# A change to a kernel

A Trainium2 kernel in raw Bass. Each change is traced through the code before it is run; then its result is given, and at the end why.

## The inputs

From the reference program:

~~~python
D_MODEL = 1024
BATCH = 1
SEQ = 256
DEPTH = 2
DEC_BATCH = 8
DEC_SEQ = 8
PAST_LEN = 1024
PAGE_SIZE = 128
N_A_LAYERS = DEPTH // 2
N_B_LAYERS = DEPTH - N_A_LAYERS
H_A = 8
DK_A = D_MODEL // (2 * H_A)
DV_A = D_MODEL // H_A
QK_W = H_A * DK_A
V_W = H_A * DV_A
IN_A_W = 2 * QK_W + 2 * V_W + 2 * H_A
CHUNK = 64
H_B = 8
HD_B = D_MODEL // H_B
QB_W = H_B * HD_B
BLOCK = 256
TOPK = 3
Q_BLOCK = 64
D_FF = 4 * D_MODEL
ALPHA = (2.0 * DEPTH) ** 0.25
BETA = (8.0 * DEPTH) ** -0.25
LN_EPS = 1e-5
F32 = jnp.float32
kernel_name = "yoco_mlstm_moba_decoder_step"
_drawn_inputs = setup_inputs
def setup_inputs(seed: int = 0) -> dict:
    key = jax.random.key(seed)
    ks = jax.random.split(key, 20)
    nrm = jax.random.normal
    n_pages = PAST_LEN // PAGE_SIZE
    n_used = DEC_BATCH * n_pages
    n_pool = (5 * n_used + 3) // 4
    page_table = jax.random.permutation(ks[0], n_pool)[:n_used].reshape(DEC_BATCH, n_pages).astype(jnp.int32)
    x_prompt = nrm(ks[1], (BATCH, SEQ, D_MODEL), F32)
    x_sample = nrm(ks[2], (DEC_BATCH, DEC_SEQ, D_MODEL), F32)
    state_C = 0.5 * nrm(ks[3], (N_A_LAYERS, DEC_BATCH, H_A, DK_A, DV_A), F32)
    state_n = nrm(ks[4], (N_A_LAYERS, DEC_BATCH, H_A, DK_A), F32)
    state_m = nrm(ks[5], (N_A_LAYERS, DEC_BATCH, H_A), F32)
    cache_k = nrm(ks[6], (n_pool, PAGE_SIZE, H_B, HD_B), F32)
    cache_v = nrm(ks[7], (n_pool, PAGE_SIZE, H_B, HD_B), F32)
    in_scale = jnp.concatenate([jnp.ones((2 * QK_W,), F32), jnp.full((V_W,), BETA, F32),
                                jnp.ones((V_W + 2 * H_A,), F32)]) * (D_MODEL ** -0.5)
    w_in_a = nrm(ks[8], (N_A_LAYERS, D_MODEL, IN_A_W), F32) * in_scale
    b_gate_a = jnp.concatenate([0.1 * nrm(ks[9], (N_A_LAYERS, H_A), F32),
                                3.0 + jax.random.uniform(ks[10], (N_A_LAYERS, H_A), F32, 0.0, 3.0)], axis=-1)
    w_out_a = nrm(ks[11], (N_A_LAYERS, V_W, D_MODEL), F32) * (V_W ** -0.5 * BETA)
    w_q_b = nrm(ks[12], (N_B_LAYERS, D_MODEL, QB_W), F32) * (D_MODEL ** -0.5)
    w_out_b = nrm(ks[13], (N_B_LAYERS, QB_W, D_MODEL), F32) * (QB_W ** -0.5 * BETA)
    kv_scale = jnp.concatenate([jnp.ones((QB_W,), F32), jnp.full((QB_W,), BETA, F32)]) * (D_MODEL ** -0.5)
    w_kv = nrm(ks[14], (D_MODEL, 2 * QB_W), F32) * kv_scale
    w_up = nrm(ks[15], (DEPTH, D_MODEL, D_FF), F32) * (D_MODEL ** -0.5)
    w_down = nrm(ks[16], (DEPTH, D_FF, D_MODEL), F32) * (D_FF ** -0.5 * BETA)
    ln_g = 1.0 + 0.02 * nrm(ks[17], (DEPTH, 2, D_MODEL), F32)
    ln_b = 0.02 * nrm(ks[18], (DEPTH, 2, D_MODEL), F32)
    return {"x_prompt": x_prompt, "x_sample": x_sample, "state_C": state_C, "state_n": state_n,
            "state_m": state_m, "cache_k": cache_k, "cache_v": cache_v, "page_table": page_table,
            "w_in_a": w_in_a, "b_gate_a": b_gate_a, "w_out_a": w_out_a, "w_q_b": w_q_b,
            "w_out_b": w_out_b, "w_kv": w_kv, "w_up": w_up, "w_down": w_down,
            "ln_g": ln_g, "ln_b": ln_b}
def setup_inputs(seed=0):
    import zlib
    import numpy as np
    out = dict(_drawn_inputs(seed))
    spreads = {}
    factors = {}
    for name, (base, spread) in spreads.items():
        noise = np.random.default_rng([zlib.crc32(name.encode()), seed]).standard_normal(out[name].shape)
        drawn = base * np.exp(spread * noise) if base else spread * noise
        out[name] = jnp.asarray(drawn.astype(out[name].dtype))
    for name, factor in factors.items():
        out[name] = (out[name] * factor).astype(out[name].dtype)
    return out
~~~

## The kernel

This version passes the check below. Parts that the changes do not touch are left out, as marked.

~~~python
import numpy as np
import concourse.bass as bass
from concourse import mybir
from contextlib import ExitStack
F32 = mybir.dt.float32
F32R = mybir.dt.float32r
I32 = mybir.dt.int32
ALU = mybir.AluOpType
ACT = mybir.ActivationFunctionType
AX = mybir.AxisListType
DM = 1024
NC8 = DM // 128
TP, TS = 256, 64
T = TP + TS
RING = 8
NB, LS = 8, 8
H = 8
DK = 64
PAGES = 8
PG = 128
NPG = NB * PAGES
# ... lines 22 to 25 left out
Q_QK, Q_O, Q_V, Q_WOA, Q_MLP0, Q_WQ, Q_WK, Q_WV, Q_WOB, Q_MLP1, N_QUADS = 0, 1, 2, 3, 4, 12, 13, 14, 15, 16, 24
ACT_QUADS = [Q_QK, Q_O, Q_V, Q_WQ, Q_WK, Q_WV]
SUM_QUADS = [Q_WOA, Q_MLP0 + 7, Q_WOB, Q_MLP1 + 7]
MLP_ORDER = [("u", 0), ("u", 1), ("d", 0), ("u", 2), ("d", 1), ("u", 3), ("d", 2), ("d", 3)]
# ... lines 30 to 35 stand in the diff
SLOPES = [2.0 ** -(h + 1) for h in range(H)]
def constants():
    p = np.arange(128)
    ident = np.eye(128, dtype=np.float32)
# ... lines 40 to 82 left out
        self.eng, self.sem, self.n, self.shift = eng, sem, 0, 0
# ... lines 84 to 92 left out
    before = sum(1 for x in range(q) if (x in ACT_QUADS) == mine and x not in SUM_QUADS)
    return (0 if mine else 1), 8 * before + t % 8 + 1
def build(nc, x_prompt, x_sample, state_C, state_n, state_m, cache_k, cache_v, page_table,
# ... lines 96 to 99 left out
    with ctx:
        at = [nc.sbuf_base + (-nc.sbuf_base) % 64]
        top = nc.sbuf_usable_end
        def put(name, shape, dt=F32, where=at):
            size = 4 * int(np.prod(shape[1:]))
            t = nc.alloc_sbuf_tensor_at(name, shape, dt, offset=where[0])
            where[0] += size + (-size) % 32
            assert where[0] <= top, (name, where[0], top)
            return t
        raw2_at = at[0] + 2 * 8192
        RBUF = [u % 2 if 4 * Q_WK <= u < 4 * Q_WV + 4 else u % 4 for u in range(4 * N_QUADS)]
# ... lines 111 to 117 stand in the diff
        XH = put("x_hi", [128, NC8, TW], F32R)
        XL = put("x_lo", [128, NC8, TW], F32R)
        qk_at = [at[0]]
        hh_at = at[0]
        HH = [put("h_hi0", [128, NC8, T], F32R)]
        og_at = [at[0]]
# ... lines 124 to 127 left out
        xs_at = [at[0]]
        VT = put("v_tok", [128, 3, H, 129])
        XS = put("x_tok", [128, 3, DM], F32, xs_at)
        FR = [put(f"fm{i}", [128, T]) for i in range(2)]
        fs_at = at[0]
# ... lines 133 to 137 left out
        ident, ones, bmask = base[:, 0:128], base[:, 128:256], base[:, 256:264]
# ... lines 139 to 161 left out
        WGL = put("wg_lo", [128, 8, 128], F32R, ewk)
# ... lines 163 to 192 left out
        nout = put("n_out", [8, 512], F32, a)
        b_ = [phase]
        KT = [put(f"k_turned{i}", [128, H, 256], F32, b_) for i in range(2)]
# ... lines 196 to 202 stand in the diff
        tmp = put("ln_tmp", [128, T], F32, lt_at)
        h1_at = [phase]
        HH.append(put("h_hi1", [128, NC8, T], F32R, h1_at))
        HL.append(put("h_lo1", [128, NC8, T], F32R, h1_at))
        pr = [b_[0]]
        L = [put(f"logits{i}", [128, 2, PAGES * PG], F32, b_) for i in range(2)]
# ... lines 209 to 211 left out
        on_at, ko_at = [b_[0] - 8192], [b_[0] - 8192]
        ON = [put(f"o_rows{i}", [128, 4, 2, 128], F32, on_at) for i in range(2)]
        KO = [put(f"turned{i}", [128, 3, 128], F32, ko_at) for i in range(2)]
        gb_at, fin_at = [on_at[0] - 8192], [b_[0]]
        gbR = put("gain_bias_rows", [128, 2, DM], F32, gb_at)
# ... lines 217 to 220 left out
        XG = put("x_sample_gained", [128, NC8, TS], F32, fin_at)
        ms = put("y_mean_std", [64, 2], F32, fin_at)
        msT = put("y_mean_std_rows", [2, 64], F32, fin_at)
# ... lines 224 to 229 stand in the diff
        sm = put("soft_small", [128, 2, 56], F32, b_)
        rs = put("ln_rstd", [128, T], F32, b_)
        nmu = put("ln_neg_mu", [128, T], F32, b_)
        QZ.append(put("q_padded1", [128, H, 4, 32], F32, b_))
        PTo.append(put("own_turned1", [64, 2, 128], F32, b_))
        UK = [put(f"kvq{i}", [128, T], F32, b_) for i in range(2)]
        at_at, yt_at = [xh_at], [xh_at]
        Yt = put("y_tok", [128, 3, DM], F32, yt_at)
        YZ = [put(f"y_rest{i}", [128, DM], F32, yt_at) for i in range(2)]
# ... lines 239 to 242 left out
        def sem(name):
            return ctx.enter_context(nc.semaphore(name))
        s_raw = [sem(f"raw_loaded{i}") for i in range(RAW)]
        s_hi, s_lo, s_mm = sem("w_hi_split"), sem("w_lo_split"), sem("tile_done")
# ... lines 247 to 284 left out
            sem(n) for n in ("gain_bias_hi", "gain_bias_cols", "ln_factors", "kvq_scaled", "n_summed", "ln_alpha")]
        s_tp, s_tc, s_tv = sem("turn_done"), sem("turn_copied"), sem("v_turn_copied")
# ... lines 287 to 293 stand in the diff
            sem(n) for n in ("q_padded_done", "pair_scored", "own_scored", "own_read", "scores_read", "softmax_bias",
                             "exp_done")]
# ... lines 296 to 302 left out
        SCORE_BANK = (4, 7, 5, 6)
        OWN_BANK, TURN_BANK = (1, 0), ((2, 3, 0, 2), (2, 1, 3, 0))
# ... lines 305 to 355 left out
        def _(sp):
            def load_unit(u):
                if RPREV[u] >= 0:
                    sp.wait_ge(s_lo, 2 * RPREV[u] + 2)
                sp.dma_start(raw[RBUF[u]][:, :, :], wsrc(u)).then_inc(s_raw[RBUF[u]], 16)
            sp.dma_start(base[:, :], c_base).then_inc(s_base, 16)
            for i in range(4):
                c = slice(256 * i, 256 * i + 256)
                sp.dma_start(XS[:, 0:2, c], x_prompt[0][:, c].rearrange("(t p) c -> p t c", p=128)).then_inc(s_x[i], 16)
            load_unit(0)
            sp.dma_start(m0, state_m[0].rearrange("b h -> h b"), allow_slow_non_contiguous=True).then_inc(s_m0, 16)
            sp.dma_start(bg[0:8, :], b_gate_a[0:1, 0:8].rearrange("a h -> h a"), allow_slow_non_contiguous=True).then_inc(s_m0, 16)
            sp.dma_start(bg[32:40, :], b_gate_a[0:1, 8:16].rearrange("a h -> h a"), allow_slow_non_contiguous=True).then_inc(s_m0, 16)
            load_unit(1)
            sp.dma_start(cml[:, :], c_mlstm).then_inc(s_ml, 16)
            sp.dma_start(sel[:, :], c_sel).then_inc(s_ml, 16)
            load_unit(2)
            load_unit(3)
            sp.dma_start(lnN[0:32, :], ln_g.rearrange("l w (c p) -> (l w c) p", p=128)).then_inc(s_ln, 16)
            sp.dma_start(lnN[32:64, :], ln_b.rearrange("l w (c p) -> (l w c) p", p=128)).then_inc(s_ln, 16)
            sp.dma_start(n0[:, :], state_n[0].rearrange("b h k -> b (h k)")).then_inc(s_n0, 16)
            sp.dma_start(table[:, :], page_table.rearrange("b p -> (b p)").unsqueeze(0)).then_inc(s_tab, 16)
# ... lines 378 to 383 left out
            sp.wait_ge(s_mt, 1)
            sp.dma_start(row_scratch[:, :], R[2][:, :]).then_inc(s_mbw, 16)
            load_unit(7)
            sp.wait_ge(s_mbw, 16)
            for h in range(H):
                sp.dma_start(MB[h][:, :], row_scratch[h:h + 1, :].to_broadcast([128, T])).then_inc(s_mb, 16)
            for u in range(8, 4 * Q_WQ + 4):
                load_unit(u)
            sp.wait_ge(s_co, 16 * 8)
            sp.wait_ge(s_po, 16 * 4)
            sp.dma_start(cat[:, :], c_attn).then_inc(s_at, 16)
            sp.wait_ge(s_tab, 16)
# ... lines 396 to 405 stand in the diff
            load_unit(4 * Q_WK)
            load_unit(4 * Q_WK + 1)
            sp.wait_ge(s_mm, 8 * Q_WQ)
            pages(0, 4)
# ... lines 410 to 429 stand in the diff
            sp.wait_ge(s_xl, 32)
            sp.wait_ge(s_ot, 4)
            for i, row in ((0, ln_g), (1, ln_b)):
                sp.dma_start(gbR[:, i, :], row[1, 1:2, :].to_broadcast([128, DM])).then_inc(s_gbr, 16)
                sp.dma_start(gb2[i:i + 1, :], row[1, 1:2, :]).then_inc(s_gbr, 16)
            for u in range(4 * Q_MLP1 + 16, NT // 2):
                load_unit(u)
            sp.wait_ge(s_yf, 1)
            sp.dma_start(y_prompt[0, 0:128, :], Yt[:, 0, :]).then_inc(s_yp, 16)
            for i in range(2):
                sp.wait_ge(s_yf, i + 2)
                c = slice(512 * i, 512 * i + 512)
                sp.dma_start(y_prompt[0, 128:256, c], Yt[:, 1, c]).then_inc(s_yp, 16)
            sp.wait_ge(s_yp, 16 * 3)
        @block.tensor
        def _(pe):
            mm = nc.tensor.matmul
            def dense(t, hi, lo, chunk_ready=None, width=T, bank_free=None):
# ... lines 448 to 452 left out
                pe.wait_ge(s_lo, t + 1)
                out = dense_bank(t)[:, 0:width]
# ... lines 455 to 463 stand in the diff
                if l == 0:
                    pe.wait_ge(s_cadd, 6)
                dense(t, XH, XL, lambda k: (s_xl, (8, 16, 32)[l] + k + 1), TW)
                ln_stats(l)
            def turn3(bank, src):
                nc.tensor.transpose(bank[:, 0:128], src[:, 0:128], ident)
                nc.tensor.transpose(bank[:, 128:256], src[:, 128:256], ident)
                return nc.tensor.transpose(bank[0:64, 256:384], src[:, 256:320], ident)
            def gates(k):
# ... lines 473 to 475 left out
                mm(ps[5][:, 0:T], WGH[:, k, :], XH[:, k, 0:T], start=(k == 0), stop=False)
                mm(ps[5][:, 0:T], WGH[:, k, :], XL[:, k, 0:T], start=False, stop=False)
                last = mm(ps[5][:, 0:T], WGL[:, k, :], XH[:, k, 0:T], start=False, stop=(k == 7))
                if k == 7:
                    last.then_inc(s_gp, 1)
# ... lines 481 to 484 left out
            for n in range(8):
# ... lines 486 to 497 left out
                nc.tensor.transpose(bank[:, 256:320], XS[0:64, 2, c], ident[0:64, 0:64]).then_inc(s_xt, 1)
# ... lines 499 to 505 left out
            pe.wait_ge(s_lo, 1)
            for k in range(8):
                last = mm(out, WL[0][:, k, :], XH[:, k, 0:T], start=False, stop=(k == 7))
            last.then_inc(s_mm, 1)
# ... lines 510 to 515 left out
            for j in range(4):
                last = nc.tensor.transpose(ps[7][:, 352 + 8 * j:360 + 8 * j], n0[:, 128 * j:128 * j + 128],
                                           ident[0:8, 0:8])
            pe.wait_ge(s_ln, 32)
            nc.tensor.transpose(ps[4][:, 0:64], lnN[:, :], ident[0:64, 0:64]).then_inc(s_lnt, 1)
# ... lines 521 to 529 left out
            for j in range(4):
                s = sel[:, j * 128:(j + 1) * 128]
                mm(ps[7][:, 64 + 64 * j:128 + 64 * j], s, atr[:, :], start=True, stop=True)
                last = mm(ps[7][:, 320 + 8 * j:328 + 8 * j], s, ael, start=True, stop=True)
            last.then_inc(s_colp, 1)
            def state_times_q():
# ... lines 536 to 538 left out
                for j in range(4):
                    for bb in range(4):
                        for h2 in range(2):
                            for half in range(2):
                                b, row, c = 4 * half + bb, 64 * h2 + 32 * half, 129 * (j % 2)
                                last = mm(cq_bank(h2, j // 2)[row:row + 32, c:c + 129],
                                          aqZ[64 * h2:64 * h2 + 64, j, b, :], C0[64 * h2:64 * h2 + 64, j, b, :],
                                          start=(j % 2 == 0 and bb == 0), stop=True, skip_group_check=True)
                last.then_inc(s_cq, 1)
# ... lines 548 to 552 left out
            def scores(h):
# ... lines 554 to 557 left out
                for s0, w, t0, n, c in ((0, 128, 0, 256, 0), (128, 128, 128, 128, 256), (256, 64, 256, 64, 384)):
                    for h2 in range(2):
                        r = slice(64 * h2, 64 * h2 + 64)
                        last = mm(ps[2 + h2][0:w, c:c + n], kT[r, h // 2, s0:s0 + w], qT[r, h // 2, t0:t0 + n],
                                  start=True, stop=True)
                last.then_inc(s_sp, 1)
# ... lines 564 to 583 left out
            def turned_back(h):
# ... lines 585 to 590 left out
                nc.tensor.transpose(ps[5][:, 256:320], HN[h % 2][r, 2, :], ident[r, r]).then_inc(s_bk, 1)
# ... lines 592 to 603 left out
            def state_step(n):
# ... lines 605 to 610 left out
                if 2 <= n < 6:
# ... lines 612 to 615 left out
                    for half in range(2):
# ... lines 617 to 619 left out
                        for c in range(4):
                            h, k0 = 2 * j + c // 2, 128 * j + 32 * c
                            last = mm(c_bank(j, half)[32 * c:32 * c + 32, :], wsK[rows, 2, k0:k0 + 32],
                                      Vm[rows, h, :, :].rearrange("p b v -> p (b v)"), start=True, stop=True,
                                      skip_group_check=True)
                        last.then_inc(s_cp, 1)
# ... lines 626 to 638 left out
            def prompt_state():
# ... lines 640 to 647 left out
                mm(ps[5][32:40, :], bmask[0:64, :], wsK[0:64, 2, :], start=True, stop=True).then_inc(s_np, 1)
            def ln_stats(l):
# ... lines 650 to 653 left out
                mm(ps[2][:, 0:T], ones, X[:, 7, :], start=False, stop=True).then_inc(s_lnp, 1)
                pe.wait_ge(s_sqd, 8 * l + 8)
                mm(ps[3][:, 0:T], ones, FS[1][:, :], start=False, stop=True).then_inc(s_lnp, 1)
            def eps_turned():
                pe.wait_ge(s_evr, 1)
                for i, w in ((0, 128), (1, 128), (2, 64)):
                    last = nc.tensor.transpose(ps[2][0:w, 8 * i:8 * i + 8], ev[0:8, 128 * i:128 * i + w],
                                               ident[0:8, 0:8])
                last.then_inc(s_evt, 1)
# ... lines 663 to 678 left out
            def y_sample_centred():
                pe.wait_ge(s_msd, 1)
                pe.wait_ge(s_ty, 8)
                nc.tensor.transpose(ps[2][0:2, 0:64], ms[:, :], ident[0:64, 0:64]).then_inc(s_mst, 1)
# ... lines 683 to 707 left out
            def p_scores(h):
# ... lines 709 to 711 left out
                mm(ps[2][:, 128:384], QA[:, h, 128:256], KA[:, h, 0:256], start=True, stop=True).then_inc(s_pS, 1)
            def p_turn(h):
# ... lines 714 to 719 left out
                nc.tensor.transpose(ps[3][:, 256:384], pl[:, 256:384], ident).then_inc(s_pT, 1)
            def p_out(h):
# ... lines 722 to 724 left out
                mm(ps[0][:, 0:256], VT[:, 0, h, 0:128], PTt[h % 2][:, 0:256], start=True, stop=True)
                mm(ps[0][:, 128:256], VT[:, 1, h, 0:128], PTt[h % 2][:, 256:384], start=False, stop=True,
# ... lines 727 to 734 left out
            def slot_free(p, k):
                i = SLOT[p, k]
# ... lines 737 to 743 stand in the diff
                    bank = slot_bank(P // 2, k)
# ... lines 745 to 751 stand in the diff
                for G in range(2):
                    for a_ in range(2):
                        for j in range(4):
                            h, c = 4 * a_ + j, 128 * G + 64 * a_
                            last = mm(slot_bank(p, 4)[32 * j:32 * j + 32, c:c + 64],
                                      QA[:, h, TP + 32 * G:TP + 32 * G + 32], KA[:, h, TP:T], start=True, stop=True,
                                      skip_group_check=True)
                last.then_inc(s_own, 1)
            def k_extra(p):
# ... lines 761 to 763 left out
                elif odd:
                    slot_free(p, 4)
                    pe.wait_ge(s_ev[0], evac(8 * Q_WK + n)[1])
# ... lines 767 to 770 left out
            def score_pair(pair):
# ... lines 772 to 780 left out
                for a_ in range(2):
                    for j in range(4):
                        last = mm(ps[SCORE_BANK[2 * a_ + r // 2]][32 * j:32 * j + 32,
# ... lines 784 to 786 left out
                last.then_inc(s_sc, 1)
            def probs_turn(G):
                pe.wait_ge(s_kA, NPG)
                pe.wait_ge(s_kD, NPG)
                pe.wait_ge(s_ex, 10 * G + 2)
                for a_ in range(2):
                    last = nc.tensor.transpose(ps[OWN_BANK[G]][0:64, 128 * a_:128 * a_ + 128], PO[:, G, a_, :], ident)
                last.then_inc(s_ptt, 1)
                for c in range(4):
# ... lines 796 to 799 left out
                    for i in range(4):
                        m = 4 * c + i
                        pe.wait_ge(s_ex, 10 * G + 2 + m // 2 + 1)
                        last = nc.tensor.transpose(ps[TURN_BANK[G][c]][:, 128 * i:128 * i + 128],
                                                   L[G][:, m // 8, 128 * (m % 8):128 * (m % 8) + 128], ident)
                    last.then_inc(s_ptt, 1)
            def o_bank(G, bb):
                return ps[4 + 2 * G + bb // 2]
            def own_values(G):
                pe.wait_ge(s_ptc, 5 * G + 1)
                pe.wait_ge(s_tv, 8)
                for bb in range(4):
                    for a_ in range(2):
                        for j in range(4):
                            h, c = 4 * a_ + j, 256 * (bb % 2) + 128 * a_
                            last = mm(o_bank(G, bb)[32 * j:32 * j + 32, c:c + 128],
                                      PTo[G][:, a_, 32 * j:32 * j + 32], VT[0:64, 2, h, 0:128],
                                      start=False, stop=True, skip_group_check=True)
                last.then_inc(s_ov, 1)
            def page_values(G, q):
                g, bb, p = NPG + 32 * G + q, q // 8, q % 8
# ... lines 821 to 833 stand in the diff
                dense(8 * Q_WV + n, XH, XL, None, TW, (s_uk, 16 + n - 1) if n >= 2 else (s_ptc, 5))
            def v_turn(n):
                pe.wait_ge(s_ev[0], evac(8 * Q_WV + n)[1])
# ... lines 837 to 839 left out
            def out_turn(G, half):
                pe.wait_ge(s_on, 2 * G + half + 1)
                for bb in (2 * half, 2 * half + 1):
                    for a_ in range(2):
                        c = 256 * (bb % 2) + 128 * a_
                        last = nc.tensor.transpose(o_bank(G, bb)[:, c:c + 128], ON[G][:, bb, a_, :], ident)
                last.then_inc(s_ot, 1)
# ... lines 847 to 878 left out
            for n in range(8):
                dense(8 * Q_WOB + n, HH[0], HL[0], (lambda k: (s_xl, 24 + k + 1)) if n == 0 else None)
# ... lines 881 to 884 left out
        def _(act):
            A = nc.scalar.activation
            own = Own(act, s_a)
            split_upto = [0]
            def split(t):
# ... lines 890 to 898 stand in the diff
                while split_upto[0] <= min(t, NT - 1):
                    split(split_upto[0])
            def tile(t):
                act.wait_ge(s_mm, t + 1)
# ... lines 903 to 910 left out
            A(WGH[:, :, 0:8], wgraw[:, :, 0:8], ACT.Copy)
            A(WGH[:, :, 32:40], wgraw[:, :, 8:16], ACT.Copy).then_inc(s_gh, 1)
            for n in range(8):
                act.wait_ge(s_xt, n + 1)
                A(XH[:, n, 0:T], x_bank(n)[:, 0:T], ACT.Copy).then_inc(s_xh, 1)
                if n < 2:
                    A(X[:, n, :], x_bank(n)[:, 0:T], ACT.Copy).then_inc(s_xfa, 1)
# ... lines 918 to 930 left out
            for n in range(8):
# ... lines 932 to 936 left out
                if n < 4:
                    A(qT[:, n, :], tile(t), ACT.Copy).then_inc(s_ev[0], 1)
                else:
                    A(kT[:, n - 4, :], tile(t), ACT.Copy, scale=DK ** -0.5).then_inc(s_ev[0], 1)
                split(t + 4)
            for n in range(8):
# ... lines 943 to 953 left out
                A(OG[:, n, :], OG[:, n, :], ACT.Copy, bias=1.0).then_inc(s_og1, 1)
# ... lines 955 to 962 left out
            def normalised(h):
# ... lines 964 to 969 left out
                A(HN[h % 2][r, 2, :], bank[r, 260:388], ACT.Copy, scale=d[r, 2:3]).then_inc(s_hn, 1)
            def v_copy(h):
                act.wait_ge(s_vt, h + 1)
                A(VT[:, 0:2, h, 0:128], ps[4][:, 0:256].rearrange("p (t c) -> p t c", t=2), ACT.Copy)
                A(VT[0:64, 2, h, 0:128], ps[4][0:64, 256:384], ACT.Copy).then_inc(s_vc, 1)
            def h_rounded(h):
                act.wait_ge(s_hg, h + 1)
                A(HH[0][:, h, :], hg[h % 2][:, :], ACT.Copy).then_inc(s_hh, 1)
            for h in range(H):
# ... lines 979 to 983 left out
                A(FR[h % 2][:, :], o, ACT.Copy).then_inc(s_ev[0], 1)
# ... lines 985 to 1001 left out
            def gain_bias(l):
                A(XH[:, :, T:TW], lnrow(lnT, l), ACT.Copy).then_inc(s_gbh, 1)
            def x_rounded(l, n):
                act.wait_ge(s_xr, 8 * l + n + 1)
                A(XH[:, n, 0:T], X[:, n, :], ACT.Copy, scale=lnT[:, 8 * l + n:8 * l + n + 1]).then_inc(s_xh, 1)
# ... lines 1007 to 1015 left out
            def prompt_state_out():
                act.wait_ge(s_np, 1)
                A(npr[:, :], ps[5][0:1, :], ACT.Copy)
                A(Wst[:, :], ps[4][:, :], ACT.Copy).then_inc(s_nadd, 1)
# ... lines 1020 to 1024 left out
            def mlp(l, q0, hl0):
                for i, (kind, g) in enumerate(MLP_ORDER):
                    for n in range(8):
# ... lines 1028 to 1046 left out
                        else:
# ... lines 1048 to 1054 left out
                            if i == 7 and l == 2:
                                act.wait_ge(s_xr, 8 * 3 + n + 1)
                                A(XG[:, n, :], X[:, n, TP:T], ACT.Copy, scale=lnT[:, 24 + n:25 + n]).then_inc(s_xg, 1)
# ... lines 1058 to 1071 left out
            def kv_out(i):
# ... lines 1073 to 1077 left out
                A(KO[i % 2][0:64, 2, :], bank[0:64, 256:384], ACT.Copy).then_inc(s_tc, 1)
# ... lines 1079 to 1083 left out
            def kvq(i):
                t, n = 8 * Q_WQ + i, i % 8
                act.wait_ge(s_uk, i + 1)
                if i >= 18:
                    act.wait_ge(s_tp, 8 + n - 1)
                to = (QA[:, n, :], KA[:, n, :], FR[n % 2][:, :])[i // 8]
                A(to, UK[i % 2][:, :], ACT.Identity, bias=cb[:, t % 4:t % 4 + 1],
# ... lines 1091 to 1097 stand in the diff
            def p_exp(h):
                act.wait_ge(s_pmx, h + 1)
                pl, st = PL[h % 2], pst[:, 8 * h:8 * h + 8]
                A(pl[:, 0:128], pl[:, 0:128], ACT.Exp, bias=st[:, 0:1], accum_out=st[:, 2:3])
                A(pl[:, 128:384], pl[:, 128:384], ACT.Exp, bias=st[:, 1:2], accum_out=st[:, 3:4]).then_inc(s_pex, 1)
            def p_copy(h):
# ... lines 1104 to 1106 left out
                A(PTt[h % 2][:, :], ps[3][:, 0:384], ACT.Copy).then_inc(s_pTc, 1)
            def p_step(i):
                if 0 <= i < H:
                    p_exp(i)
                if 0 <= i - 2 < H:
                    act.wait_ge(s_pV, i - 2 + 1)
                    A(AT[:, i - 2, :], ps[0][:, 0:256], ACT.Copy).then_inc(s_pA, 1)
                if 0 <= i - 1 < H:
                    p_copy(i - 1)
            def q_lay(G):
                act.wait_ge(s_qzz, G + 1)
                if G == 0:
                    act.wait_ge(s_ev[0], evac(8 * Q_WQ + 7)[1])
                for bb in range(4):
                    ins = A(QZ[G][:, :, bb, 8 * bb:8 * bb + 8],
                            QA[:, :, TP + 32 * G + 8 * bb:TP + 32 * G + 8 * bb + 8], ACT.Copy)
                ins.then_inc(s_qz, 1)
            def k_copy(P):
                act.wait_ge(s_half, P + 1)
                if P >= 4:
                    act.wait_ge(s_sc, P // 2 - 1)
                A(KT[P // 2 % 2][:, 0:4, 128 * (P % 2):128 * (P % 2) + 128],
                  slot_bank(P // 2, 2 * (P % 2))[:, :].rearrange("p (h t) -> p h t", h=4), ACT.Copy).then_inc(s_kA, 1)
            def k_extra(p):
                n, odd = divmod(p - K_FIRST, 2)
                if p == K_FIRST + 16:
                    pass
# ... lines 1134 to 1141 stand in the diff
                    act.wait_ge(s_sm, G + 1)
                if i < 2:
                    A(PO[:, G, i, :], PO[:, G, i, :], ACT.Exp, bias=nbo[:, i:i + 1],
# ... lines 1145 to 1151 left out
            def probs_copy(G):
                act.wait_ge(s_ptt, 5 * G + 1)
                A(PTo[G][:, :, :], ps[OWN_BANK[G]][0:64, 0:256].rearrange("p (a r) -> p a r", a=2), ACT.Copy).then_inc(s_ptc, 1)
                for c in range(4):
                    act.wait_ge(s_ptt, 5 * G + c + 2)
                    A(PT[G][:, 4 * c:4 * c + 4, :], ps[TURN_BANK[G][c]][:, :].rearrange("p (m r) -> p m r", m=4),
                      ACT.Copy).then_inc(s_ptc, 1)
            def out_copy(G, half):
                act.wait_ge(s_ot, 2 * G + half + 1)
                for bb in (2 * half, 2 * half + 1):
# ... lines 1162 to 1164 left out
                    ins = A(AO[:, :, 8 * b:8 * b + 8], src, ACT.Copy)
                ins.then_inc(s_ao, 1)
            for P in range(NPG):
                p = P // 2
                k_copy(P)
                if P in (1, 3):
                    q_lay(P // 2)
                if P % 2 and K_FIRST <= p <= K_FIRST + 16:
                    k_extra(p)
                if 45 <= P < 55:
# ... lines 1175 to 1182 stand in the diff
            probs_copy(1)
            act.wait_ge(s_tv, 8)
            for q in range(2):
# ... lines 1186 to 1193 left out
            for n in range(8):
                A(HH[0][:, n, 0:TP], AT[:, n, :], ACT.Copy).then_inc(s_xhp, 1)
# ... lines 1196 to 1198 left out
            for n in range(8):
                A(HH[0][:, n, TP:T], AO[:, n, :], ACT.Copy).then_inc(s_xh, 1)
# ... lines 1201 to 1212 left out
            A(msT[:, :], ps[2][0:2, 0:64], ACT.Copy).then_inc(s_msc, 1)
            for half in range(2):
                act.wait_ge(s_yz, half + 1)
                A(Yt[0:64, 2, 512 * half:512 * half + 512], ps[4 + half][0:64, :], ACT.Copy, scale=rsc[0:64, 2:3])\
# ... lines 1217 to 1222 left out
        def _(dve):
            V = nc.vector
            own = Own(dve, s_d)
# ... lines 1226 to 1233 stand in the diff
                    split(split_upto[0])
            V.memset(WGH[:, :, :].bitcast(F32), 0.0)
            V.memset(WGL[:, :, :].bitcast(F32), 0.0).then_inc(s_gz, 1)
            def x_rest(n):
# ... lines 1238 to 1240 left out
                V.tensor_tensor(XL[:, n, 0:T], x_bank(n)[:, 0:T], XH[:, n, 0:T].bitcast(F32), ALU.subtract)\
# ... lines 1242 to 1244 left out
            for n in range(8):
                x_rest(n)
                if n == 0:
# ... lines 1248 to 1250 left out
                    V.tensor_tensor(WGL[:, :, 32:40], wgraw[:, :, 8:16], WGH[:, :, 32:40].bitcast(F32),
                                    ALU.subtract).then_inc(s_gl, 1)
# ... lines 1253 to 1275 left out
            V.tensor_tensor(R[5][:, TP:T].rearrange("p (b t) -> p b t", t=LS),
                            R[4][:, TP:T].rearrange("p (b t) -> p b t", t=LS),
                            bcast(R[2][:, ends], 2, LS), ALU.subtract).then_inc(s_wsl, 1)
            V.tensor_tensor(atr[:, :].rearrange("p (b t) -> p b t", t=LS), bcast(m0, 2, LS),
                            R[2][:, TP:T].rearrange("p (b t) -> p b t", t=LS), ALU.subtract).then_inc(s_al, 1)
            V.tensor_tensor(ael, m0, R[2][:, ends], ALU.subtract).then_inc(s_al, 1)
# ... lines 1282 to 1329 left out
            def divisors(h):
# ... lines 1331 to 1334 left out
                dp, ds = bank[:, 128:259:130], bank[r, 388:389]
# ... lines 1336 to 1367 left out
            def residual(l, t, scale):
                n = t % 8
                dve.wait_ge(s_mm, t + 1)
# ... lines 1371 to 1376 left out
            def x_low(l, n):
                dve.wait_ge(s_xh, (8, 16, 32)[l] + n + 1)
                V.scalar_tensor_tensor(XL[:, n, 0:T], X[:, n, :], lnT[:, 8 * l + n:8 * l + n + 1],
                                       XH[:, n, 0:T].bitcast(F32), ALU.mult, ALU.subtract).then_inc(s_xl, 1)
# ... lines 1381 to 1463 left out
            def mlp(l, q0, c0):
                for i, (kind, g) in enumerate(MLP_ORDER):
                    for n in range(8):
                        t = 8 * (q0 + i) + n
                        f, sq, bank = FR[n % 2], FS[n % 2], dense_bank(t)
                        if kind == "u":
# ... lines 1470 to 1474 left out
                            dve.wait_ge(s_mm, t + 1)
# ... lines 1476 to 1481 left out
                            V.tensor_tensor(HL[g % 2][:, n, :], sq[:, :], HH[g % 2][:, n, :].bitcast(F32),
                                            ALU.subtract).then_inc(s_hl, 1)
# ... lines 1484 to 1489 left out
                        else:
# ... lines 1491 to 1508 left out
                            dve.wait_ge(s_mm, t + 1)
# ... lines 1510 to 1519 left out
            def kvq(i):
                t = 8 * Q_WQ + i
                u, bank = UK[i % 2], dense_bank(t)
                dve.wait_ge(s_mm, t + 1)
# ... lines 1524 to 1528 left out
            for i in range(8):
                t = 8 * Q_WQ + i
                if i == 0:
                    split_to(t + 4)
# ... lines 1533 to 1539 stand in the diff
                if h >= 2:
                    dve.wait_ge(s_pT, h - 1)
                pl, st = PL[h % 2], pst[:, 8 * h:8 * h + 8]
# ... lines 1543 to 1556 left out
            def k_copy(P):
                dve.wait_ge(s_used, P + 1)
                if P >= 4:
                    dve.wait_ge(s_sc, P // 2 - 1)
                V.tensor_copy(KT[P // 2 % 2][:, 4:8, 128 * (P % 2):128 * (P % 2) + 128],
                              slot_bank(P // 2, 2 * (P % 2) + 1)[:, :].rearrange("p (h t) -> p h t", h=4))\
# ... lines 1563 to 1567 left out
                dve.wait_ge(s_ownr, 1)
            def k_extra(p):
                n, odd = divmod(p - K_FIRST, 2)
# ... lines 1571 to 1578 stand in the diff
            def logits(G, c):
                bsum = parts(G)[0]
                bank = ps[SCORE_BANK[c]]
# ... lines 1582 to 1615 left out
            def scale_out(G, half):
                rden = sm[:, G, 54:56]
                for c in (2 * half, 2 * half + 1):
                    bb, a_ = 2 * (c // 2), c % 2
                    if a_ == 0:
                        dve.wait_ge(s_used, NPG + 32 * G + 8 * bb + 16)
# ... lines 1622 to 1631 left out
            for P in range(NPG):
                p = P // 2
                k_copy(P)
                if P == 33:
                    dve.wait_ge(s_sc, 16)
# ... lines 1637 to 1641 left out
                elif P == 39:
                    block_max(0)
                elif P == 41:
                    left_out(0)
                    biases(0)
                if P % 2 and K_FIRST <= p <= K_FIRST + 16:
                    k_extra(p)
                if P % 2 == 0 and 5 <= p < 13:
                    rebuilt(1, p - 5)
            for i in range(2):
                dve.wait_ge(s_to[i], 32 * 4)
            dve.wait_ge(s_sc, 32)
# ... lines 1654 to 1664 stand in the diff
                    left_out(1)
                elif n == 2:
                    biases(1)
# ... lines 1668 to 1679 left out
            for n in range(8):
                dve.wait_ge(s_xhp, n + 1)
                V.tensor_tensor(HL[0][:, n, 0:TP], AT[:, n, :], HH[0][:, n, 0:TP].bitcast(F32), ALU.subtract)
            scale_out(1, 1)
            for n in range(8):
# ... lines 1685 to 1690 stand in the diff
                if n == 0:
                    gain_bias(2)
                split_to(t + 3)
# ... lines 1694 to 1757 left out
def kernel(**inputs):
# ... lines 1759 to 1764 left out
    for name, a in named.items():
        arrays[f"in_{name}_dram"] = a
        args.append(nc.dram_tensor(f"in_{name}_dram", a.shape, mybir.dt.from_np(a.dtype), kind="ExternalInput").ap())
    for i, shape in enumerate(OUTS):
        args.append(nc.dram_tensor(f"out_{i}_dram", shape, F32, kind="ExternalOutput").ap())
# ... lines 1770 to 1772 left out
~~~

## The check

Each version is built for the chip and then run in the instruction-level simulator with its race detector on. The run must end, and the outputs must be finite and agree with the reference within bounds. A version can fail by a data race, a semaphore race, a deadlock, NaN or inf, wrong values, a read of memory that it has not written, or a refusal by the build. The simulator fills memory that was never written with NaN and refuses most reads of bytes that still belong to an earlier tile. The race detector takes semaphore waits and drains, with what follows from them, as order. Queue order serves between TensorE's matmuls and transposes, except in the row-tile case below; on another engine it does not order a compute instruction's write after an earlier compute instruction's read, whatever the distance. It also counts as data races, when nothing orders them, two engines on one PSUM bank and 32-partition quadrant, reads included; two matmuls from different row tiles of one tiling mode into one bank and quadrant; and two Pool instructions in which different Q7 cores both read or both write the same 16 partitions, the cores being counted from each operand's start partition. A wait on an engine's compute instruction covers its earlier compute instructions. Most reads of SBUF or PSUM bytes last written under another tensor's name are refused, padding included.

## Change 1, to the kernel above

~~~diff
--- before.py
+++ after.py
@@ -30,6 +30,19 @@
 NT = 8 * N_QUADS
 TW = T + 2
 RAW, SPL = 4, 4
+PLACE = [t % 2 if Q_WK <= t // 8 <= Q_WV else t % SPL for t in range(NT)]
+PLACE_BEFORE = [max((w for w in range(t) if PLACE[w] == PLACE[t]), default=-1) for t in range(NT)]
+EARLY, LEFT_OUT = 6, 50
+PAGE_AT = [g % RING for g in range(NPG)]
+_turn = [RING + i for i in range(EARLY)] + list(range(RING))
+for _v in range(NPG):
+    if _v == LEFT_OUT:
+        _turn = [b for b in _turn if not RING <= b < RING + 4]
+    PAGE_AT.append(_turn[0])
+    _turn = _turn[1:] + _turn[:1]
+PAGE_BEFORE = [max((w for w in range(g) if PAGE_AT[w] == PAGE_AT[g]), default=-1) for g in range(2 * NPG)]
+PAGE_LOADS = [PAGE_AT[:g + 1].count(PAGE_AT[g]) for g in range(2 * NPG)]
+PLACES_FREE = max(g for g in range(2 * NPG) if RING <= PAGE_AT[g] < RING + 4) + 1
 K_FIRST = 2
 SLOTS = [(p, k) for p in range(NPG // 2) for k in range(5) if k < 4 or K_FIRST <= p <= K_FIRST + 16]
 SLOT = {pk: i for i, pk in enumerate(SLOTS)}
@@ -111,7 +124,9 @@
         RUSE = [RBUF[:u + 1].count(RBUF[u]) for u in range(4 * N_QUADS)]
         RPREV = [max((w for w in range(u) if RBUF[w] == RBUF[u]), default=-1) for u in range(4 * N_QUADS)]
         raw = [put(f"raw{i}", [128, 8, 256]) for i in range(RAW)]
+        wh_at = [at[0] + 2 * 4096]
         WH = [put(f"w_hi{i}", [128, 8, 128], F32R) for i in range(SPL)]
+        wl_at = [at[0] + 2 * 4096]
         WL = [put(f"w_lo{i}", [128, 8, 128], F32R) for i in range(SPL)]
         X = put("x", [128, NC8, T])
         xh_at = at[0]
@@ -196,7 +211,9 @@
         pt_at = [phase]
         PT = [put(f"probs_turned{i}", [128, 16, 128], F32, pt_at) for i in range(2)]
         raw_at = [raw2_at]
-        page = [put(f"page{i}", [128, DM], F32, w_) for i, w_ in enumerate([b_] * 4 + [raw_at] * 4)]
+        sq_at = [fs_at]
+        page = [put(f"page{i}", [128, DM], F32, w_)
+                for i, w_ in enumerate([b_] * 4 + [raw_at] * 4 + [wh_at] * 2 + [wl_at] * 2 + [sq_at])]
         var = put("ln_var", [128, T], F32, lt_at)
         sd = put("ln_std", [128, T], F32, lt_at)
         ev = put("ln_eps_row", [128, T], F32, lt_at)
@@ -224,6 +241,8 @@
         assert fin_at[0] <= b_[0] + 4096
         gb2 = put("gain_bias_pair", [2, DM], F32, h1_at)
         evc, vc, rsc, nmr = [fin[:, i, :] for i in range(4)]
+        qz_at = [b_[0]]
+        page.append(put("page13", [128, DM], F32, qz_at))
         QZ = [put("q_padded0", [128, H, 4, 32], F32, b_)]
         PTo = [put("own_turned0", [64, 2, 128], F32, b_)]
         PO = put("own_probs", [128, 2, 2, 64], F32, b_)
@@ -287,7 +306,7 @@
         s_to = [sem(f"turn_out{i}") for i in range(2)]
         s_pS, s_pmx, s_pex, s_pnm, s_pT, s_pTc, s_pV, s_pA = [
             sem(n) for n in ("pS_done", "p_max", "p_exp", "p_norm", "p_turn", "p_turn_copied", "p_out", "p_out_copied")]
-        s_in = [sem(f"page_in{i}") for i in range(RING)]
+        s_in = [sem(f"page_in{i}") for i in range(RING + EARLY)]
         s_used, s_half = sem("page_used"), sem("page_half_turned")
         s_ov = sem("own_values_done")
         s_qz, s_sc, s_own, s_ownr, s_Lr, s_sm, s_ex = [
@@ -396,10 +415,10 @@
             def load_page(g):
                 cache, index = (cache_k, g) if g < NPG else (cache_v, g - NPG)
                 number = sp.value_load(table[0:1, index:index + 1], min_val=0, max_val=cache_k.shape[0] - 1)
-                if g >= RING:
-                    sp.wait_ge(s_used, g - RING + 1)
-                sp.dma_start(page[g % RING][:, :], cache[bass.ds(number, 1)].rearrange("a t h d -> (a t) (h d)"))\
-                    .then_inc(s_in[g % RING], 16)
+                if PAGE_BEFORE[g] >= 0:
+                    sp.wait_ge(s_used, PAGE_BEFORE[g] + 1)
+                sp.dma_start(page[PAGE_AT[g]][:, :], cache[bass.ds(number, 1)].rearrange("a t h d -> (a t) (h d)"))\
+                    .then_inc(s_in[PAGE_AT[g]], 16)
             def pages(first, last):
                 for g in range(first, last):
                     load_page(g)
@@ -410,20 +429,36 @@
             sp.wait_ge(s_lo, 8 * Q_WQ + 8)
             pages(4, 8)
             load_unit(4 * Q_WK + 2)
+            sp.wait_ge(s_mm, 8 * Q_WQ + 8)
+            pages(8, 12)
+            load_page(NPG)
+            pages(12, 16)
+            load_page(NPG + 1)
+            pages(16, 18)
             load_unit(4 * Q_WK + 3)
-            pages(8, 22)
+            pages(18, 21)
+            load_page(NPG + 2)
+            pages(21, 24)
+            load_page(NPG + 3)
+            pages(24, 26)
             load_unit(4 * Q_WV)
-            pages(22, 30)
+            pages(26, 30)
+            load_page(NPG + 4)
+            pages(30, 34)
             load_unit(4 * Q_WV + 1)
-            pages(30, 40)
+            pages(34, 37)
+            sp.wait_ge(s_sc, 16)
+            load_page(NPG + 5)
+            pages(37, 42)
             load_unit(4 * Q_WV + 2)
-            pages(40, NPG + 9)
+            pages(42, NPG)
+            pages(NPG + EARLY, NPG + 17)
             load_unit(4 * Q_WV + 3)
-            pages(NPG + 9, NPG + 19)
+            pages(NPG + 17, NPG + 27)
             load_unit(4 * Q_WOB)
-            pages(NPG + 19, NPG + 28)
+            pages(NPG + 27, NPG + 36)
             load_unit(4 * Q_WOB + 1)
-            pages(NPG + 28, 2 * NPG)
+            pages(NPG + 36, 2 * NPG)
             sp.wait_ge(s_used, 2 * NPG)
             for u in range(4 * Q_WOB + 2, 4 * Q_MLP1 + 16):
                 load_unit(u)
@@ -455,9 +490,9 @@
                 for k in range(8):
                     if chunk_ready is not None:
                         pe.wait_ge(*chunk_ready(k))
-                    mm(out, WH[t % SPL][:, k, :], hi[:, k, 0:width], start=(k == 0), stop=False)
-                    mm(out, WH[t % SPL][:, k, :], lo[:, k, 0:width], start=False, stop=False)
-                    last = mm(out, WL[t % SPL][:, k, :], hi[:, k, 0:width], start=False, stop=(k == 7))
+                    mm(out, WH[PLACE[t]][:, k, :], hi[:, k, 0:width], start=(k == 0), stop=False)
+                    mm(out, WH[PLACE[t]][:, k, :], lo[:, k, 0:width], start=False, stop=False)
+                    last = mm(out, WL[PLACE[t]][:, k, :], hi[:, k, 0:width], start=False, stop=(k == 7))
                 last.then_inc(s_mm, 1)
             def first_dense(t, l):
                 pe.wait_ge(s_gb, l + 1)
@@ -737,7 +772,7 @@
                 if i >= 4:
                     pe.wait_ge(*slot_read(*SLOTS[i - 4]))
             def turn_page(P):
-                pe.wait_ge(s_in[P % RING], 16 * (P // RING + 1))
+                pe.wait_ge(s_in[PAGE_AT[P]], 16 * PAGE_LOADS[P])
                 for half in range(2):
                     k = 2 * (P % 2) + half
                     slot_free(P // 2, k)
@@ -745,7 +780,7 @@
                     for j in range(4):
                         h = 4 * half + j
                         last = nc.tensor.transpose(bank[:, 128 * j:128 * j + 128],
-                                                   page[P % RING][:, 128 * h:128 * h + 128], ident)
+                                                   page[PAGE_AT[P]][:, 128 * h:128 * h + 128], ident)
                     last.then_inc((s_half, s_used)[half], 1)
             def own_scores(p):
                 slot_free(p, 4)
@@ -821,13 +856,13 @@
                 if q == 0:
                     pe.wait_ge(s_ptc, 5 * G + 5)
                     pe.wait_ge(s_Lr, 6 if G == 0 else 8)
-                pe.wait_ge(s_in[g % RING], 16 * (g // RING + 1))
+                pe.wait_ge(s_in[PAGE_AT[g]], 16 * PAGE_LOADS[g])
                 for a_ in range(2):
                     for j in range(4):
                         h, c = 4 * a_ + j, 256 * (bb % 2) + 128 * a_
                         last = mm(o_bank(G, bb)[32 * j:32 * j + 32, c:c + 128],
                                   PT[G][:, 8 * a_ + p, 32 * j:32 * j + 32],
-                                  page[g % RING][:, 128 * h:128 * h + 128],
+                                  page[PAGE_AT[g]][:, 128 * h:128 * h + 128],
                                   start=(bb % 2 == 0 and p == 0 and a_ == 0), stop=True, skip_group_check=True)
                 last.then_inc(s_used, 1)
             def v_tile(n):
@@ -890,9 +925,11 @@
                 u = t // 2
                 if t % 2 == 0:
                     act.wait_ge(s_raw[RBUF[u]], 16 * RUSE[u])
-                if t >= SPL:
-                    act.wait_ge(s_mm, t - SPL + 1)
-                A(WH[t % SPL][:, :, :], raw[RBUF[u]][:, :, 128 * (t % 2):128 * (t % 2) + 128], ACT.Copy)\
+                if PLACE_BEFORE[t] >= 0:
+                    act.wait_ge(s_mm, PLACE_BEFORE[t] + 1)
+                if t == 8 * Q_WOB + 2:
+                    act.wait_ge(s_used, PLACES_FREE)
+                A(WH[PLACE[t]][:, :, :], raw[RBUF[u]][:, :, 128 * (t % 2):128 * (t % 2) + 128], ACT.Copy)\
                     .then_inc(s_hi, 1)
                 split_upto[0] = t + 1
             def split_to(t):
@@ -1091,7 +1128,7 @@
                   scale=QSCALE if i < 8 else 1.0).then_inc(s_ev[0], 1)
             for i in range(8):
                 t = 8 * Q_WQ + i
-                split_to(t + 4)
+                split_to(min(t + 4, 8 * Q_WK + 1))
                 if i == 0:
                     rstd(1)
                 kvq(i)
@@ -1134,8 +1171,8 @@
                 elif odd:
                     kv_out(n)
                 else:
-                    split_to(8 * Q_WK + n + 3)
                     kvq(8 + n)
+                    split_to(8 * Q_WK + n + 2)
             def exp_step(G, i):
                 nb, nbo, acc = soft(G)
                 if i == 0:
@@ -1175,8 +1212,8 @@
                     exp_step(0, P - 45)
             probs_copy(0)
             for n in range(8):
-                split_to(8 * Q_WV + n + 3)
                 kvq(16 + n)
+                split_to(8 * Q_WV + n + 2)
                 if n >= 3:
                     exp_step(1, 2 * n - 6)
                     exp_step(1, 2 * n - 5)
@@ -1226,8 +1263,8 @@
             split_upto = [0]
             def split(t):
                 dve.wait_ge(s_hi, t + 1)
-                V.tensor_tensor(WL[t % SPL][:, :, :], raw[RBUF[t // 2]][:, :, 128 * (t % 2):128 * (t % 2) + 128],
-                                WH[t % SPL][:, :, :].bitcast(F32), ALU.subtract).then_inc(s_lo, 1)
+                V.tensor_tensor(WL[PLACE[t]][:, :, :], raw[RBUF[t // 2]][:, :, 128 * (t % 2):128 * (t % 2) + 128],
+                                WH[PLACE[t]][:, :, :].bitcast(F32), ALU.subtract).then_inc(s_lo, 1)
                 split_upto[0] = t + 1
             def split_to(t):
                 while split_upto[0] <= min(t, NT - 1):
@@ -1533,7 +1570,7 @@
                     stats(1)
                     refined(1)
                 kvq(i)
-                split_to(t + 4)
+                split_to(min(t + 4, 8 * Q_WK + 1))
             dve.wait_ge(s_at, 16)
             def p_max(h):
                 dve.wait_ge(s_pS, h + 1)
@@ -1571,8 +1608,8 @@
                 if p == K_FIRST + 16:
                     own_read(p)
                 elif not odd:
-                    split_to(8 * Q_WK + n + 3)
                     kvq(8 + n)
+                    split_to(8 * Q_WK + n + 2)
             def parts(G):
                 s = sm[:, G, :]
                 return s[:, 22:30], s[:, 30:38], s[:, 38:46], s[:, 46:48], s[:, 48:50], s[:, 50:52], s[:, 52:54]
@@ -1654,11 +1691,11 @@
             for c in (0, 2, 1, 3):
                 logits(1, c)
             for n in range(8):
-                split_to(8 * Q_WV + n + 3)
                 if n >= 1:
                     dve.wait_ge(s_tp, 8 + n)
                     v_copy(n - 1)
                 kvq(16 + n)
+                split_to(8 * Q_WV + n + 2)
                 if n == 0:
                     block_max(1)
                 elif n == 1:
@@ -1685,6 +1722,7 @@
                 dve.wait_ge(s_xh, 8 * 3 + n + 1)
                 V.tensor_tensor(HL[0][:, n, TP:T], AO[:, n, :], HH[0][:, n, TP:T].bitcast(F32), ALU.subtract)\
                     .then_inc(s_xl, 1)
+            split_to(8 * Q_WOB + 3)
             for n in range(8):
                 t = 8 * Q_WOB + n
                 residual(2, t, None)
~~~

### Trace

1. The hunks, in order.
 - Tables: `PLACE`, `PLACE_BEFORE`, `PAGE_AT`, `PAGE_BEFORE`, `PAGE_LOADS`, `PLACES_FREE`.
 - `wh_at`/`wl_at` mark the starts of WH[2] and WL[2].
 - `page` grows to 13 tiles, adding two over WH[2..3], two over WL[2..3] and one at `fs_at`. `page13` lies at the start of `q_padded0`.
 - `s_in` grows from 8 to 14 semaphores.
 - `load_page` uses the tables. The SP order is redrawn with six early value pages and waits on `s_mm` and `s_sc`.
 - `dense`, `turn_page` and `page_values` index by table.
 - ACT split waits on `PLACE_BEFORE`, and at t=122 on `s_used`.
 - The splits of WQ, WK and WV move on ACT and DVE. DVE gains `split_to(8*Q_WOB+3)`.

2. Weight places. Tiles 104..119 take t%2, all others t%4. `PLACE_BEFORE` gives 104→100, 105→101, 106→104, 119→117, 120→118, 121→119, 122→102, 123→103. ACT waits `s_mm` at that index plus one before writing WH. DVE writes WL after `s_hi`, so it inherits the wait. PE reads the same PLACE after `s_lo >= t+1`. No tile in 104..121 touches places 2 or 3.

3. Value page places, with v=g-64. v 0..5 take places 8..13, and v 6..13 take 0..7. v 14..19 take 8..13, 20..27 take 0..7, 28..33 take 8..13, 34..41 take 0..7, 42..47 take 8..13, and 48,49 take 0,1. At v=50 the list is 2..7,8..13,0,1; places 8..11 drop out. Then 50..55 take 2..7, 56 and 57 take 12 and 13, 58,59 take 0,1, and 60..63 take 2..5. The last user of 8..11 is v=45, g=109, so `PLACES_FREE` = 110.

4. Is each page loaded once? K ranges 0-4, 4-8, 8-12, 12-16, 16-18, 18-21, 21-24, 24-26, 26-30, 30-34, 34-37, 37-42, 42-64 cover all. Values 64..69 come singly, then 70 onward. `PAGE_LOADS` counts by g, and loads within one place rise in g: place 8 sees 64, 78, 92, 106. Each reload waits for the prior use, so its `s_in` cannot mix two flights.

5. First writes over WH and WL. `load_page(64)` follows `sp.wait_ge(s_mm, 8 * Q_WQ + 8)`, i.e. 104, so tiles 102 and 103 are multiplied. Their `s_lo` preceded those matmuls, so DVE's read of WH is covered too. On return, t=122 waits `s_used` 110, and WH[2] is wholly rewritten before a read. WL[2] is written after `s_hi`. These bytes close.

6. `page13` has 1024·4 = 4096 bytes. `q_padded0` has 8·4·32·4 = 4096, so `own_turned0` is untouched. Its old readers are group 0 scores, pairs 0..15. `sp.wait_ge(s_sc, 16)` stands before `load_page(NPG + 5)`. The last use is v=57. The y-tail tiles reaching this area (`assert fin_at[0] <= b_[0] + 4096`) have visible writers only in the final stage, such as `x_sample_gained` under `l == 2`.

7. Can `s_sc` 16 deadlock SP? Pages to 36 are loaded by then. DVE at P=33 already waits `s_sc` 16 before copying page 34. `turn_page(36)` needs an earlier slot's evacuation, namely page 34's copy. Score pair 15 must therefore come before page 36 on PE, and its data is loaded. No cycle.

8. WQ splits: `split_to(min(t + 4, 105))`. ACT at i=4 splits 104 on `s_mm` 101, and at i=5 splits 105 on 102. Both precede WK. Unit 54 waits `s_lo` 106 (tile 105 split), reached there.

9. WK splits: after `kvq(8+n)`, up to 106+n. ACT's split(106) needs `s_mm` 105, which that kvq depended on. DVE runs its kvq first, which feeds `s_uk` to ACT, and only then waits `s_hi`. The exchange is acyclic.
 Unit 55 waits `s_lo` 108 (n=1, P=9) with pages to 17 loaded. Unit 56 waits 110 (n=3, P=17), pages to 25. Unit 57 waits 112 (n=5, P=25), pages to 33. Unit 58 waits 114 (n=7, P=33), pages to 41. Each has a lead of eight pages.

10. WV splits: after `kvq(16+n)`, up to 114+n, ending at 121. `v_tile(n)` waits `s_uk` 16+n-1, the kvq right before its own split on both engines, so no later `s_tp` wait stands between.
 Unit 59 waits `s_lo` 116, after kvq(17), with pages to v=16 loaded. Page v=16 waits use of v=2. Tile 118 is needed by `v_tile(6)`. Unit 60 follows v=26, which waits use of v=12, and serves tile 120, split after kvq(22). Does PE use v=12 before it needs kvq(23)? The PE interleave is left out. The old order already demanded v=10 used before kvq(21), thus before `v_tile(7)`, so the new demand is two pages more and one kvq later. No cycle is shown.
 Unit 61 waits `s_lo` 120 (n=5) and follows v=35, which waits use of v=21.

11. Tail: tiles 122 and 123. DVE's added split waits `s_hi` 124. ACT's place for these splits is left out. ACT's own waits on `s_mm` 103 and 104 and `s_used` 110 need no DVE residual; of the splits `dense(120)` and `dense(121)` need only `s_lo` 121 and 122, already given. A loop would need a hidden ACT wait on a residual before the splits; nothing printed shows one.

12. `page12` at `fs_at`: 4096 bytes. Two FS tiles of 320·4 = 1280 would make 2560, leaving 1536 bytes over whatever comes next. The definitions after `fs_at` are left out. Constants over these bytes would be destroyed; scratch would not.
 Who uses FS meanwhile? Printed uses are `ln_stats` and the MLP squares. `load_page(68)` follows page 29's wait `s_used` 22. DVE `rebuilt(1, p-5)` runs up to P=24, possibly after that load, and its operands are left out. If it used scratch there, this would race. FR lies below `fs_at`, so the kvq copies are clear. The next LN use follows residual(2), after `s_mm` 121, behind v=57 on PE.

13. Six more semaphores and views inside existing areas: `page13` ends where `q_padded0` ends, so space does not grow. The total semaphore count cannot be formed. Transposes and matmuls from new F32 tiles have the same shapes as before.

14. Weighing: the ring tables, counts and splits are consistent. The riskiest access is the value DMA over WH/WL places 2 and 3, closed by `sp.wait_ge(s_mm, 8 * Q_WQ + 8)` on entry and `act.wait_ge(s_used, PLACES_FREE)` on exit. The open residue is `page12` over hidden neighbours, a possible race or foreign read with no printed line for it. A pass is forecast.

Verdict before the run: it passes the check (chance of passing: 73 in 100).

### Result

The version passed the check. It also gave the right result on a Trainium2 chip.

## Why change 1 passed

A near version deadlocked:

~~~text
DeadlockException: Deadlock detected!
simulate(): machine quiescent with 7 timeline(s) still parked — deadlock:
  Core 0: SP waits for DVE, DVE waits for PE, PE waits for SP.
  Core 0: SP is stuck at I-450 (DMACopy, kernel.py:379): w_lo_split (Sem105) is 107 and must be >= 108. DVE I-12666 (TensorTensor, kernel.py:1265) would add 1, but comes 8 instructions after I-12654, where DVE is stuck; 84 more instructions would add to it.
  Core 0: DVE is stuck at I-12654 (EventSemaphore, just before kernel.py:1597): page_used (Sem232) is 8 and must be >= 9. PE I-5687 (Matmult, kernel.py:781) would add 1, but comes 8 instructions after I-5678, where PE is stuck; 119 more instructions would add to it.
[cut]
~~~

From that version to this one:

~~~diff
--- before.py
+++ after.py
@@ -430,5 +430,4 @@
             pages(4, 8)
             load_unit(4 * Q_WK + 2)
-            load_unit(4 * Q_WK + 3)
             sp.wait_ge(s_mm, 8 * Q_WQ + 8)
             pages(8, 12)
@@ -436,20 +435,22 @@
             pages(12, 16)
             load_page(NPG + 1)
-            pages(16, 20)
+            pages(16, 18)
+            load_unit(4 * Q_WK + 3)
+            pages(18, 21)
             load_page(NPG + 2)
-            pages(20, 22)
+            pages(21, 24)
+            load_page(NPG + 3)
+            pages(24, 26)
             load_unit(4 * Q_WV)
-            pages(22, 25)
-            load_page(NPG + 3)
-            pages(25, 28)
+            pages(26, 30)
             load_page(NPG + 4)
-            pages(28, 30)
+            pages(30, 34)
             load_unit(4 * Q_WV + 1)
-            pages(30, 35)
+            pages(34, 37)
             sp.wait_ge(s_sc, 16)
             load_page(NPG + 5)
-            pages(35, 40)
+            pages(37, 42)
             load_unit(4 * Q_WV + 2)
-            pages(40, NPG)
+            pages(42, NPG)
             pages(NPG + EARLY, NPG + 17)
             load_unit(4 * Q_WV + 3)
~~~

The place most easily broken is the position of weight loads among page loads on SP. `load_unit(4 * Q_WK + 3)` is unit 55, and its predecessor in the raw buffer is unit 53, so it waits for `s_lo` 108, the split of tile 107. The change moved that split behind `kvq(8 + n)` with `split_to(8 * Q_WK + n + 2)`. Tile 107 now falls at n = 1, p = 4, P = 9, after `k_copy(8)` and `k_copy(9)`, so pages 8 and 9 must already be on their way. Here `pages(16, 18)` stands before the unit, so pages to 17 are issued.

The near version put unit 55 directly after unit 54, with only pages 0 to 7 issued. Its message shows this: SP at `w_lo_split` 107 needing 108; DVE at `page_used` 8 needing 9, which is `k_copy(8)`; PE waiting for SP, likely for page 8. The `w_lo_split` add comes 8 instructions behind DVE's stuck wait.

In the earlier passing kernel unit 55 also preceded page 8, but `split_to(t + 4)` in the WQ loop split tile 107 at t = 103, before any page was needed. The rule comes from the code and the message: a wait on an in-order issuer must not need work that depends on its own later loads.

The trace in hindsight. The forecast was right. One detail of step 10 is false: the demand does not come one kvq later. The old order split tile 120 before `kvq(21)` and the new one splits it after `kvq(22)`, before `kvq(23)`, so it comes two kvqs later. This only loosens the demand and leaves the forecast standing. Step 9 decided it: unit 55 waits for 108 at P = 9 with pages to 17 issued, and units 56, 57 and 58 wait for 110, 112 and 114 at P = 17, 25 and 33, with pages to 25, 33 and 41. Recounted, each holds, and the near version lacks exactly the first lead. Step 3's 110 for `PLACES_FREE` also recounts. Steps 10, 11 and 12 rested partly on left-out lines: the PE interleave, ACT's place for the splits of 122 and 123, and the neighbours of `fs_at`. The pass shows that no deadlock and no detected race or foreign read arose there in the simulator. The correct chip result is one run and does not prove the order.

To carry over. When splits move later and one queue issues both weight and page loads, compute for each weight load the semaphore value it waits for and the page index at which that value is reached, then check that all those pages are issued before it.
